# A change to a kernel

A Trainium2 kernel in raw Bass. Each change is traced through the code before it is run; then its result is given, and at the end why.

## The inputs

From the reference program:

~~~python
D_MODEL = 1024
BATCH = 1
SEQ = 256
DEPTH = 2
CHUNK = 64
HEAD_DIM = 64
ROPE_THETA = 10000.0
EPS = 1e-6
A_Q_HEADS = (D_MODEL // 2) // HEAD_DIM
A_KV_HEADS = A_Q_HEADS // 4
A_WINDOW = 128
A_PREV_CHUNKS = A_WINDOW // CHUNK
B_KEY_DIM = 128
B_VAL_DIM = 128
B_HEADS = (D_MODEL // 2) // B_VAL_DIM
B_BLOCK = 32
C_HEADS = D_MODEL // HEAD_DIM
C_PREV_CHUNKS = 8
REL_CLIP = 128
D_FF = 2816
CONV_WIDTH = 3
A_Q_DIM = A_Q_HEADS * HEAD_DIM
A_KV_DIM = A_KV_HEADS * HEAD_DIM
B_QK_DIM = B_HEADS * B_KEY_DIM
B_V_DIM = B_HEADS * B_VAL_DIM
EVEN_IN = A_Q_DIM + 2 * A_KV_DIM + 2 * B_QK_DIM + 2 * B_V_DIM
EVEN_MIX = A_Q_DIM + B_V_DIM
EVEN_SPLITS = (A_Q_DIM,
               A_Q_DIM + A_KV_DIM,
               A_Q_DIM + 2 * A_KV_DIM,
               A_Q_DIM + 2 * A_KV_DIM + B_QK_DIM,
               A_Q_DIM + 2 * A_KV_DIM + 2 * B_QK_DIM,
               A_Q_DIM + 2 * A_KV_DIM + 2 * B_QK_DIM + B_V_DIM)
C_DIM = C_HEADS * HEAD_DIM
ODD_IN = 3 * C_DIM
DEPTH_2 = 1
def setup_inputs(seed=0):
    out = dict(first_inputs(seed))
    for name, value in second_inputs(seed + 1).items():
        if name != "x":
            out[name + "_2"] = value
    return out
def setup_inputs(seed=0):
    import zlib
    import numpy as np
    out = dict(_drawn_inputs(seed))
    spreads = {}
    factors = {'even_sinks': 8.0,
     'hgrn_norm_w': 2.735,
     'ffn_conv_b': 3.299,
     'g_mix_2': 3.317,
     'b_forget_2': 40.728,
     'g_q_moba_2': 8.0,
     'g_k_moba_2': 8.0,
     'g_q_fox_2': 8.0,
     'g_k_fox_2': 8.0,
     'g_q_mem_2': 8.0,
     'g_k_mem_2': 8.0,
     'g_mem_2': 8.0,
     'g_ffn_2': 4.08}
    for name, (base, spread) in spreads.items():
        noise = np.random.default_rng([zlib.crc32(name.encode()), seed]).standard_normal(out[name].shape)
        drawn = base * np.exp(spread * noise) if base else spread * noise
        out[name] = jnp.asarray(drawn.astype(out[name].dtype))
    for name, factor in factors.items():
        out[name] = (out[name] * factor).astype(out[name].dtype)
    return out
~~~

## The kernel

This version passes the check below. Parts that the changes do not touch are left out, as marked.

~~~python
from contextlib import ExitStack
import numpy as np
import concourse.bass as bass
from concourse import mybir
F32 = mybir.dt.float32
F32R = mybir.dt.float32r
U32 = mybir.dt.uint32
ALU = mybir.AluOpType
ACT = mybir.ActivationFunctionType
AX = mybir.AxisListType
P = 128
S = 256
NT = S // P
D = 1024
# ... lines 15 to 17 left out
HD = 64
EPS = 1e-6
MASKED = -3.0e38
CHUNK = 64
BLK = 32
# ... lines 23 to 27 left out
STREAM = [
# ... lines 29 to 33 left out
    ("moba_qk", 8, 1, 1024), ("both_v", 8, 1, 1024), ("fox_qk", 8, 1, 1024), ("mem_q", 8, 1, 512), ("forget", 1, 8, 128),
    ("gates", 24, 8, 128), ("branches", 12, 4, 256), ("merge_out", 8, 1, 1024),
    ("lead2", 6, 4, 256), ("up2", 38, 8, 128), ("down2", 22, 1, 1024),
]
FIRST, COUNT, WIDTH, NK, COLS = {}, {}, [], {}, {}
for _name, _n, _k, _c in STREAM:
    FIRST[_name], COUNT[_name], NK[_name], COLS[_name] = len(WIDTH), _n, _k, _c
    WIDTH += [_k * _c] * _n
UNITS = len(WIDTH)
# ... lines 43 to 47 left out
DIST = {"up0": (1, 0), "up1": (1, 0), "up2": (1, 0), "odd_qk": (7, 1), "odd_out": (7, 1), "lead1": (7, 1),
        "gates": (7, 1), "branches": (7, 1), "merge_out": (7, 1), "lead2": (7, 1)}
STEP, LINE = 16, 128
LO_RING, HI_RING = RAW * UNIT + LINE + STEP, RAW * UNIT + LINE + 7 * STEP
def ring():
# ... lines 53 to 56 left out
    for n in range(UNITS):
        both, last_owner = [], -1
        for i, size in enumerate((HI_RING, LO_RING)):
# ... lines 60 to 63 left out
            rest = STEP * ((7, 0)[i] - DIST.get(names[n], (0, 0))[i]) % LINE
# ... lines 65 to 74 left out
AT, GIVER = ring()
# ... lines 76 to 80 left out
def constants():
    f = np.float32
    tok = np.arange(S, dtype=f)[:, None]
    inv = f(10000.0) ** (-np.arange(0, HD, 2, dtype=f) / f(HD))
    ang = tok * inv[None, :]
    inv2 = f(1.0) / (f(500000.0) ** (np.arange(8, dtype=f) * f(2.0) / f(16)))
    ang2 = tok * inv2[None, :]
    def by_tile(a):
        return a.reshape(NT, P, -1).transpose(1, 0, 2).reshape(P, -1)
    rope_a = np.concatenate([by_tile(np.cos(ang)), by_tile(np.sin(ang)), by_tile(-np.sin(ang))], 1)
    rope_m = np.concatenate([by_tile(np.cos(ang2)), by_tile(np.sin(ang2)), by_tile(-np.sin(ang2))], 1)
    q = np.arange(P)[:, None]
    k = np.arange(S)[None, :]
    def scores_mask(ok):
        return np.concatenate([np.where(ok(q, k[:, :P]), 0, MASKED), np.where(ok(q + P, k), 0, MASKED)], 1)
    window = scores_mask(lambda a, b: (b // CHUNK <= a // CHUNK) & (b // CHUNK >= a // CHUNK - 2))
    causal = scores_mask(lambda a, b: b <= a)
    m, l = np.arange(P)[:, None], np.arange(P)[None, :]
# ... lines 99 to 111 stand in the diff
        return list(w[:, cols].reshape(-1, P, len(cols)))
    def columns(w, cols, width=P):
        return [w[:, cols[c:c + width]].reshape(-1, P, width).transpose(1, 0, 2).reshape(P, -1) for c in range(0, len(cols), width)]
    def by_k(w):
        return [x[:, c:c + UNIT] for x in columns(w, r(w.shape[1]), 256) for c in (0, UNIT)]
    def up(w):
        return by_k(w[:, two[:LEADS * 256]]) + columns(w, two[LEADS * 256:])
    r = np.arange
    heads = np.concatenate([r(HD * x, HD * x + HD) for p in range(4) for x in (p, 4 + p)] + [r(512, 768)])
    two = np.concatenate([np.concatenate([r(P * j, P * j + P), FF + r(P * j, P * j + P)]) for j in range(KF)])
    pairs = np.concatenate([np.concatenate([r(P * j, P * j + P), D + r(P * j, P * j + P)]) for j in range(8)])
    even, odd, w2 = a["even_w_in"][0], a["odd_w_in"][0], a["w_in_2"][0]
    u = rows(even, heads) + columns(even, r(1280, 1792)) + columns(even, r(768, 1280))
    i = even[:, 1792:2304].reshape(4, 2, P, 512).transpose(0, 2, 1, 3).reshape(4, P, UNIT)
    u += list(i) + by_k(even[:, 2304:2816]) + by_k(a["w_mem_kv_2"][0])
    out = rows(a["even_w_out"][0], r(D))
    u += out[4:] + out[:4]
    u += up(a["ffn_w_up"][0]) + rows(a["ffn_w_down"][0], r(D))
    u += rows(odd, r(2048, 3072)) + columns(odd, pairs) + rows(a["odd_w_out"][0], r(D))
    u += up(a["ffn_w_up"][1]) + rows(a["ffn_w_down"][1], r(D))
# ... lines 132 to 138 stand in the diff
    u += rows(a["w_out_2"][0], r(D))
    u += up(np.concatenate([a["w_gate_2"][0], a["w_up_2"][0]], 1)) + rows(a["w_down_2"][0], r(D))
    weights = np.zeros((UNITS, P, UNIT), np.float32)
    for n, x in enumerate(u):
        weights[n, :, :x.shape[1]] = x
    nw = a["norm_w"]
    gains = np.stack([nw[0][0], a["g_mem_2"][0], *nw[0][1:], *nw[1], a["g_mix_2"][0], a["g_ffn_2"][0]])
    conv = np.concatenate([a["ffn_conv_w"], a["ffn_conv_b"][:, None]], 1)
    conv = conv.reshape(2, 4, KF, P).transpose(3, 0, 2, 1).reshape(P, 2 * KF * 4)
    head_gains = np.concatenate([a[x][0] for x in (
# ... lines 149 to 155 stand in the diff
    table[:, :CHUNK, S - CHUNK:] = MASKED
    return {
        "weights": weights, "first_gain": nw[0][0].reshape(KD, P).T, "gains": np.repeat(gains[:, None, :], P, 1), "conv": conv, "head_gains": head_gains, "rows_in": rows_in,
        "lb": lb, "hgrn_w": a["hgrn_norm_w"], "rel": table, "x": a["x"][0], "mem": a["mem_2"][0],
    }
def build(nc, dram, out):
    with ExitStack() as ctx:
        def sb(name, shape, dt=F32, stack=ctx):
            return stack.enter_context(nc.sbuf_tensor(name, [P, *shape], dt))
        sems = {}
        def sem(name):
            sems[name] = ctx.enter_context(nc.semaphore(name))
            return sems[name]
# ... lines 169 to 175 left out
        gain = sb("gain", [2, D])
# ... lines 177 to 186 left out
        causal = sb("causal", [384])
# ... lines 188 to 194 left out
        half = sb("half", [16])
        warm = sb("warm", [8])
        ss = sb("ss", [2, 2, 2])
        ms = sb("ms", [2, 2])
        rstd = sb("rstd", [2, 2])
        hs = sb("hs", [2, 16])
        hm = sb("hm", [2, 16])
        hr = sb("hr", [2, 16])
        top = sb("top", [20, 2])
        neg = sb("neg", [20, 2])
        tot = sb("tot", [20, 2])
# ... lines 206 to 212 stand in the diff
            h_lo = sb("h_lo", [KF, S], F32R, r)
            gate = sb("gate", [24, S], F32, r)
        with ExitStack() as r:
            q_t = sb("q_t0", [4, S], F32, r)
            k_t = sb("k_t0", [S], F32, r)
            qk = sb("qk0", [NT, 640], F32, r)
            rot = sb("rot0", [640], F32, r)
            va = sb("va", [NT, P], F32, r)
            hq = sb("hq", [HB, S], F32, r)
            hf = sb("hf", [HB, S], F32, r)
            hk = sb("hk", [HB, S], F32, r)
# ... lines 224 to 227 left out
            window = sb("window", [384], F32, r)
            keep = sb("keep", [S], F32, r)
# ... lines 230 to 247 left out
        with ExitStack() as r:
# ... lines 249 to 253 left out
            qc = sb("qc", [NT, 512], F32, r)
        ps = ctx.enter_context(nc.psum_tensor("ps", [P, 8, 512], F32))
        state = ([hf[:, 2 * i:2 * i + 2, :].rearrange("p a b -> p (a b)") for i in range(2)]
                 + [hk[:, 2 * i:2 * i + 2, :].rearrange("p a b -> p (a b)") for i in range(2)]
                 + [state_own[:, i].rearrange("p a b -> p (a b)") for i in range(3)])
        state = [s.rearrange("p (h e) -> p h e", h=HB) for s in state]
        m_hi = lo[:, LO_RING - (RAW - FEW) * UNIT:].rearrange("p (k s) -> p k s", s=S)
        m_lo = hi[:, HI_RING - (RAW - FEW) * UNIT:].rearrange("p (k s) -> p k s", s=S)
        def hi_at(n):
            return hi[:, AT[n][0]:AT[n][0] + UNIT]
        def lo_at(n):
            return lo[:, AT[n][1]:AT[n][1] + UNIT]
        def raw_at(n):
# ... lines 267 to 272 stand in the diff
        early_in, const_in, ident_in = sem("early_in"), sem("const_in"), sem("ident_in")
        x_in, x_half_in, mem_in = [sem("x_in0"), sem("x_in1")], sem("x_half_in"), [sem("mem_in0"), sem("mem_in1")]
        gain_in = [sem("gain_in0"), sem("gain_in1")]
        first_gain_in, input_weighed = sem("first_gain_in"), sem("input_weighed")
        bias_in = [sem(f"bias_in{i}") for i in range(4)]
        out_in, half_made = sem("out_in"), sem("half_made")
        hi_done, lo_done = sem("hi_done"), sem("lo_done")
        unit_used = sem("unit_used")
        tile_done = sem("tile_done")
        set_up = sem("set_up")
        scaled_ms, summed_ms, rooted = sem("scaled_ms"), sem("summed_ms"), sem("rooted")
# ... lines 284 to 287 left out
        scored, row_max, maxed, powed = sem("scored"), sem("row_max"), sem("maxed"), sem("powed")
# ... lines 289 to 296 left out
        mk_ready, mk_turned, mk_evac = sem("mk_ready"), sem("mk_turned"), sem("mk_evac")
        dve_sink, act_sink = sem("dve_sink"), sem("act_sink")
        roped, a_turned, a_evac = sem("roped"), sem("a_turned"), sem("a_evac")
        lb_sub, lb_sig, lb_done = sem("lb_sub"), sem("lb_sig"), sem("lb_done")
        qf_evac, f_done, ln_done, cum_done = sem("qf_evac"), sem("f_done"), sem("ln_done"), sem("cum_done")
        exp_done, last_done, exp3_done, dec_done = sem("exp_done"), sem("last_done"), sem("exp3_done"), sem("dec_done")
        hv_evac, gated = sem("hv_evac"), sem("gated")
        kend_turned, kend_evac, st_made, st_evac = sem("kend_turned"), sem("kend_evac"), sem("st_made"), sem("st_evac")
        kv_made, stated, o_made, hgrn_out = sem("kv_made"), sem("stated"), sem("o_made"), sem("hgrn_out")
        q_evac, k_evac, v_evac = (sem(x) for x in ("q_evac", "k_evac", "v_evac"))
        m_evac, v2_evac, f_evac, c_evac = sem("m_evac"), sem("v2_evac"), sem("f_evac"), sem("c_evac")
# ... lines 308 to 314 stand in the diff
        block = ctx.enter_context(nc.Block())
        ATT = {"a": (0, 8, HD), "c": (8, 16, HD), "m": (24, 8, HD), "f": (32, 8, HD), "x": (40, 4, P)}
        COLUMN = {"a": 0, "c": 0, "m": 0, "f": 8, "x": 16}
        def third_heads(k):
            n = 2 * k
            return [("m", n), ("m", n + 1)] if n < 8 else [("f", n - 8), ("f", n - 7)] if n < 16 else [("x", n - 16), ("x", n - 15)]
        def branch_y(part, b):
            if b == 2:
                return (h_hi, h_lo)[part][:, 16:20, :]
            return y_br[:, b, part]
        FEATURE_MAJOR = (3, 6, 8)
# ... lines 326 to 348 left out
        def scaled_count(a):
            return a + 1 - ATT["c"][0]
# ... lines 351 to 365 left out
        def _(sp):
            def gain_load(g):
                if g >= 3:
                    sp.wait_ge(weighed, half_count(g - 2, 1, 1))
                sp.dma_start(gain[:, g % 2, :], dram["gains"][g]).then_inc(gain_in[g % 2], 16)
            def bias_load(hh):
                if hh < 4:
                    sp.wait_ge(unit_used, last("down0"))
                else:
                    sp.wait_ge(row_max, ATT["c"][0] + hh - 3)
                sp.dma_start(bias[:, hh % 4, :], dram["rel"][hh]).then_inc(bias_in[hh % 4], 16)
            BIAS_AT = {last("down0") + RAW + 1: range(4)}
            for j in range(1, 7):
                BIAS_AT[FIRST["odd_qk"] + 2 * j + RAW + 2] = (2 * j + 2, 2 * j + 3)
            loads = [
                (rope_a[:, :, :, :].rearrange("p a t f -> p (a t f)"), dram["c_rope_a"]),
                (rows_in[:, :], dram["rows_in"].partition_broadcast(P)),
                (lb_in[:, :], dram["lb"]),
                (keep[:, :], dram["c_keep"]),
                (window[:, :], dram["c_window"]), (block_causal, dram["c_block"]),
                (hw[:, :], dram["hgrn_w"].partition_broadcast(P)),
                (head_gain[:, :], dram["head_gains"].partition_broadcast(P)),
# ... lines 388 to 397 stand in the diff
            for n in range(UNITS):
                if n == 1:
                    sp.dma_start(first_gain[:, :], dram["first_gain"]).then_inc(first_gain_in, 16)
                if n == 2:
                    sp.dma_start(h[:, 1, :], dram["x"][P:S, :]).then_inc(x_in[1], 16)
                if n == FEW:
                    gain_load(1)
                    for t in range(NT):
                        sp.dma_start(mem_x[:, t, :], dram["mem"][t * P:(t + 1) * P, :]).then_inc(mem_in[t], 16)
                for g in GAIN_AT.get(n, ()):
                    gain_load(g)
                if n >= FEW:
                    if GIVER[n] >= 0:
                        sp.wait_ge(unit_used, GIVER[n] + 1)
                    for dst, src in loads[2 * (n - FEW):2 * (n - FEW) + 2]:
# ... lines 413 to 418 stand in the diff
            for c in range(2):
                sp.wait_ge(resid, 20 + 2 + c + 1)
                sp.dma_start(out[P:S, 512 * c:512 * c + 512], h[:, 1, 512 * c:512 * c + 512]).then_inc(out_in, 16)
            sp.wait_ge(out_in, 48)
        @block.gpsimd
        def _(pool):
            pool.memset(half[:, :], -0.5).then_inc(set_up, 1)
            def root(*gains):
                for t in range(NT):
                    for g in gains:
                        n = norm_count(g, t)
                        if n == 1:
                            pool.wait_ge(set_up, 1)
                        if g < 2:
                            pool.wait_ge(squared, 2 * n)
                            pool.tensor_scalar(ms[:, g % 2, t:t + 1], ss[:, g % 2, t, 0:1], ss[:, g % 2, t, 1:2], EPS, ALU.add, ALU.add).then_inc(scaled_ms, 1)
# ... lines 435 to 438 left out
            def head_roots(i, nh, d):
                pool.wait_ge(head_sum, i + 1)
                pool.tensor_scalar(hm[:, i % 2, :nh], hs[:, i % 2, :nh], 1.0 / d, EPS, ALU.mult, ALU.add).then_inc(head_ms, 1)
# ... lines 442 to 453 left out
            pool.wait_ge(turned, 4)
            pool.wait_ge(gain_in[1], 16)
            for t in range(NT):
                pool.wait_ge(mem_in[t], 16)
                for c in range(2):
                    cols = slice(512 * c, 512 * c + 512)
                    pool.tensor_tensor(xhat[:, t, cols], mem_x[:, t, cols], gain[:, 1, cols], ALU.mult).then_inc(weighed, 1)
            root(1)
            pool.wait_ge(exp_done, 2)
            pool.wait_ge(key_made, 1)
# ... lines 464 to 470 stand in the diff
            for i in range(2):
                head_roots(i, 4, P)
            root(2, 3)
            low(0)
            root(4, 5)
            root(6, 7)
            low(1)
            root(8, 9)
            for i in (4, 5, 6, 7):
# ... lines 480 to 485 stand in the diff
        def _(act):
            done = [0]
            def round_unit(n):
                w = WIDTH[n]
                act.wait_ge(raw_in[n % RAW], 16 * (n // RAW + 1))
                act.activation(hi_at(n)[:, :w], raw_at(n)[:, :w], ACT.Copy).then_inc(hi_done, 1)
            def units(upto):
                while done[0] < upto:
                    round_unit(done[0])
                    done[0] += 1
# ... lines 496 to 504 left out
            def square_tokens(g, t, src, *waits):
                square(g, t, [src[:, t, 0:512], src[:, t, 512:D]], waits)
            def square_sum(g, t, p):
                square_tokens(g, t, h, (resid, 4 * p + 2 * t + 1), (resid, 4 * p + 2 * t + 2))
            def turned_hi(stage, base, dst, tiles=(0, 1)):
                for t in tiles:
                    for kh in range(2):
                        act.wait_ge(turned, turns_before(stage) + 2 * t + kh + 1)
                        act.activation(token_half(dst, kh, t), split4(bank(base + 2 * t + kh)), ACT.Copy).then_inc(y_hi_done, 1)
# ... lines 514 to 524 left out
            def head_square(i, src, nh, d):
                if i >= 2:
                    act.wait_ge(head_sum, i - 1)
                act.activation(head_junk(i)[:, :nh * d].rearrange("p (a b) -> p a b", a=nh), src, ACT.Square).then_inc(head_sq, 1)
            def exps(stage, hh):
                a, col = ATT[stage][0] + hh, COLUMN[stage] + hh
# ... lines 531 to 533 left out
                for t in range(NT):
                    c = slice(256 * t, 256 * t + 256) if stage == "x" else slice(P * t, P + 256 * t)
                    src = ps[:, a % 2, c] if stage == "x" else sc[:, a % 2, c]
                    e = act.activation(pr[:, a % 2, c], src, ACT.Exp, bias=neg[:, col, t:t + 1], accum_out=tot[:, col, t:t + 1])
                e.then_inc(powed, 1)
            def scale_probs(stage, hh):
                a, col = ATT[stage][0] + hh, COLUMN[stage] + hh
                act.wait_ge(sums_inverted, scaled_count(a))
                for t in range(NT):
                    c = slice(S * t, S * t + S) if stage == "x" else slice(P * t, P + S * t)
# ... lines 544 to 605 left out
            for t in range(NT):
                act.wait_ge(rooted, norm_count(1, t))
                for c in range(2):
                    act.wait_ge(weighed, half_count(1, t, c))
                    cols = slice(512 * c, 512 * c + 512)
# ... lines 611 to 645 left out
            def fill_copy(p):
                act.wait_ge(unit_used, FIRST["fill"] + 2 * p + 2)
                dst = (hg, mk, mv)[p // 2][:, :, 256 * (p % 2):256 * (p % 2) + 256]
                act.activation(dst, bank(6).rearrange("p (t c) -> p t c", t=NT), ACT.Copy).then_inc(fill_evac, 1)
# ... lines 650 to 679 left out
            def out_hi(e):
                act.wait_ge(mixed, ATT["c"][0] + 4 * e + 4)
# ... lines 682 to 725 left out
            for t in range(NT):
                act.activation(qc[:, t, :], bank(2 * t), ACT.Copy).then_inc(c_evac, 1)
            units(last("mem_q") + 4)
            for t in range(NT):
                act.wait_ge(head_sum, 7 + t)
                act.wait_ge(c_evac, t + 1)
                head_square(8 + t, qc[:, t, :].rearrange("p (a b) -> p a b", a=4), 4, P)
            def gate_copy(u):
                act.wait_ge(unit_used, FIRST["gates"] + 2 * u + 2)
                act.activation(gate[:, 2 * u:2 * u + 2, :].rearrange("p a b -> p (a b)"), bank(6 + u % 2), ACT.Copy).then_inc(gate_evac, 1)
            def heads_copy(first, n, dst, q_tiles, base):
                for b in range(n):
                    kh, t = b % 2, b // 2
                    act.wait_ge(heads_turned, first + b + 1)
                    act.activation(token_half(dst, kh, t), split4(bank(base + b)), ACT.Copy,
# ... lines 741 to 746 left out
            units(FIRST["gates"] + 6)
            heads_copy(4, 4, qkf_t, 4, 2)
            gate_copy(1)
            for k in range(10):
                units(FIRST["gates"] + 2 * k + 8)
                for stage, hh in third_heads(k):
                    exps(stage, hh)
                if k == 0:
                    for t in range(NT):
                        act.wait_ge(heads_turned, 8 + t + 1)
                        act.activation(qc_t[:, :, t * P:(t + 1) * P], split4(bank(4 + t)), ACT.Copy, scale=P ** -0.5).then_inc(heads_evac, 1)
                if k == 1:
                    act.wait_ge(forget, 1)
# ... lines 760 to 791 left out
            assert done[0] == UNITS
        @block.tensor
        def _(pe):
            def wait_unit(n):
                pe.wait_ge(lo_done, n + 1)
            def tokens_unit(name, n, t, base, y, splits, lo_last=False, y_lo_at=None):
                yh, yl = y
                k, tok = n - FIRST[name], slice(t * P, (t + 1) * P)
                for i, (x, w) in enumerate(((yh, hi_at), (yl, hi_at), (yh, lo_at)) if lo_last else ((yh, hi_at), (yh, lo_at), (yl, hi_at))):
# ... lines 801 to 804 left out
                    for half_, (c0, cw) in enumerate(splits):
# ... lines 806 to 808 left out
            def last_unit(y):
                n, k = UNITS - 1, COUNT["down2"] - 1
# ... lines 811 to 815 left out
            def tokens_by(name, base, y, splits=((0, 512), (512, 512)), entry=None, stage=None, before_last=lambda: None, needs=None, turn_next=lambda: None):
# ... lines 817 to 819 left out
                def by_tile(first, count, leads, is_tail):
# ... lines 821 to 835 left out
                    for n in range(first, first + count):
# ... lines 837 to 841 left out
                        if n == UNITS - 1:
# ... lines 843 to 863 left out
            def features_of(n, outs, y, nk=KD, cols=P, stage=None):
                pe.wait_ge(lo_done, n + 1)
                yh, yl = y
                for f, dst in enumerate(outs):
                    for k in range(nk):
                        if stage is not None and k % 4 == 0:
                            pe.wait_ge(y_lo_done, 4 * stage + 3 + k // 4)
                        at = slice(k * cols + f * P, k * cols + (f + 1) * P)
                        for w, x, first, final in ((hi_at, yh, True, False), (hi_at, yl, False, False), (lo_at, yh, False, True)):
                            mm = pe.matmul(dst, w(n)[:, at], x(k), start=first and k == 0, stop=final and k == nk - 1)
                return mm
            def features_pair(n, dst):
                pe.wait_ge(lo_done, n + 1)
                for k in range(KD):
                    at = slice(k * P, (k + 1) * P)
                    pe.matmul(dst, hi_at(n)[:, at], y_both[:, :, k, :], start=k == 0, stop=False)
                    mm = pe.matmul(dst[:, 0:S], lo_at(n)[:, at], y_hi[:, k, :], start=False, stop=k == KD - 1)
# ... lines 881 to 883 left out
            def turn(stage, src, base, t, ready, count):
                for kh in range(2):
                    pe.wait_ge(ready, 2 * count - 1 + kh if ready is normed else count)
                    for kk in range(4):
                        mm = pe.transpose(ps[:, base + 2 * t + kh, kk * P:(kk + 1) * P],
                                          src[:, t, (4 * kh + kk) * P:(4 * kh + kk + 1) * P], ident[:, :])
# ... lines 890 to 900 left out
            def turn_heads(src, t, c0, b, signal, n=4):
                for kk in range(n):
                    mm = pe.transpose(ps[:, b, kk * P:(kk + 1) * P], src[:, t, c0 + kk * P:c0 + (kk + 1) * P], ident[:, :])
                mm.then_inc(signal, 1)
            def operands(stage, hh):
                if stage == "a":
                    g, p = hh // 4, hh % 4
                    r = slice(64 * g, 64 * g + 64)
# ... lines 909 to 911 left out
                r = slice(64 * (hh % 2), 64 * (hh % 2) + 64)
                if stage == "c":
                    return q1_t[r, hh // 2, :], k1_t[r, hh // 2, :], lambda kt: v1[:, kt, hh * HD:(hh + 1) * HD]
                tile = qkm_t if stage == "m" else qkf_t
                off = 0 if stage == "m" else 512
                return tile[r, hh // 2, :], tile[r, 4 + hh // 2, :], lambda kt: v2[:, kt, off + hh * HD:off + (hh + 1) * HD]
            def place(hh, t):
                return ps[:, 4 + t, hh * HD:(hh + 1) * HD]
            def scores(stage, hh):
                a = ATT[stage][0] + hh
                q, k, _ = operands(stage, hh)
                if a >= 2:
                    pe.wait_ge(powed if stage == "x" and hh >= 2 else row_max, a - 1)
                for t in range(NT):
# ... lines 926 to 935 stand in the diff
                if stage == "a":
                    pe.wait_ge(powed, a + 1)
                else:
                    pe.wait_ge(probs_scaled, scaled_count(a))
                if a >= 2:
                    pe.wait_ge(probs_copied, a - 1)
                for i in range(4 if stage == "x" else 3):
                    to = (0, 2, 1, 3)[i] if stage == "x" else i
                    mm = pe.transpose(ps[:, 2 + a % 2, to * P:(to + 1) * P], pr[:, a % 2, i * P:(i + 1) * P], ident[:, :])
                mm.then_inc(probs_turned, 1)
            def mix(hh):
# ... lines 947 to 954 left out
            def mix_pair(stage, p):
                a = ATT[stage][0] + 2 * p
                pe.wait_ge(probs_copied, a + 2)
                dst = mixed_bank(p)[:, p % 2, :]
                for kt in range(NT):
                    for i in range(2):
                        _, _, v = operands(stage, 2 * p + i)
                        mm = pe.matmul(dst[HD * i:HD * i + HD, kt * P:S], v(kt), pt[:, (a + i) % 2, S * kt:S * kt + (S, P)[kt]],
# ... lines 963 to 965 left out
            def mix_memory(hh):
                a = ATT["x"][0] + hh
# ... lines 968 to 1006 left out
            def fill(first, a, b):
                for i, k in ((first + step // KD, step % KD) for step in range(a, b)):
# ... lines 1009 to 1012 left out
                    n, c = FIRST["fill"] + 2 * p + k // 4, slice(256 * (k % 4), 256 * (k % 4) + 256)
# ... lines 1014 to 1020 left out
            def kv(b):
                if b:
                    pe.wait_ge(stated, b)
                r = slice(BLK * (b % 4), BLK * (b % 4) + BLK)
# ... lines 1025 to 1028 left out
            def hgrn(t):
                for hh in range(HB):
                    cols = slice(hh * P, (hh + 1) * P)
# ... lines 1032 to 1039 left out
            def even_part(u, t):
                n, k, tok = FIRST["even_out"] + u, (u + 4) % 8, slice(t * P, (t + 1) * P)
# ... lines 1042 to 1057 left out
            for t in range(NT):
                tok = slice(t * P, (t + 1) * P)
# ... lines 1060 to 1089 left out
            pe.wait_ge(row_max, 8)
# ... lines 1091 to 1111 left out
            def feed_forward(layer, stage, base, turn_next=lambda: None):
                up = FIRST[f"lead{layer}"]
                def lead(t):
                    tok = slice(t * P, (t + 1) * P)
                    for j in range(LEADS):
                        for half_ in range(2):
# ... lines 1118 to 1127 left out
                            for i, (x, w) in enumerate(order):
# ... lines 1129 to 1132 left out
                                for kk in range(4):
                                    k, c = 4 * half_ + kk, slice(256 * kk, 256 * kk + 256)
# ... lines 1135 to 1178 left out
            def out_part(k, t):
                n, tok = FIRST["odd_out"] + k, slice(t * P, (t + 1) * P)
# ... lines 1181 to 1215 left out
            pe.wait_ge(row_max, ATT["c"][0] + 16)
# ... lines 1217 to 1231 left out
            def gate_unit(u):
                if u >= 2:
                    pe.wait_ge(gate_evac, u - 1)
                for f in range(2):
                    n = FIRST["gates"] + 2 * u + f
                    features_of(n, [ps[:, 6 + u % 2, f * S:(f + 1) * S]], of_tiles(Y)).then_inc(unit_used, 1)
            pe.wait_ge(v2_evac, 2)
            n = FIRST["forget"]
# ... lines 1240 to 1242 left out
            for b in range(4):
                pe.wait_ge(m_ready, b // 2 + 1)
                turn_heads(qkm, b // 2, 512 * (b % 2), 2 + b, heads_turned)
            gate_unit(0)
            pe.wait_ge(heads_evac, 4)
            for b in range(4):
                pe.wait_ge(f_ready, b // 2 + 1)
                turn_heads(qkf, b // 2, 512 * (b % 2), 2 + b, heads_turned)
            gate_unit(1)
            pe.wait_ge(heads_evac, 8)
            pe.wait_ge(z_done, 1)
            def turn_pairs(k):
                for stage, hh in third_heads(k):
                    turn_probs(stage, hh)
            def mix_heads(heads):
                for stage, hh in heads:
                    if stage == "x":
                        mix_memory(hh)
# ... lines 1261 to 1268 stand in the diff
                    for t in range(NT):
                        pe.wait_ge(c_ready, t + 1)
                        turn_heads(qc, t, 0, 4 + t, heads_turned)
                if k == 2:
                    pe.wait_ge(heads_evac, 10)
                if k:
                    turn_pairs(k - 1)
                if k in (6, 8):
                    pe.wait_ge(br_lo, k // 2 - 2)
                if k >= 2:
# ... lines 1279 to 1301 left out
        def _(dve):
# ... lines 1303 to 1311 left out
            def link(ins):
                links[0] += 1
                ins.then_inc(dve_link, 1)
# ... lines 1315 to 1317 left out
            def weigh(g, t, halves, order=(0, 1), waits=None):
                if t == 0:
                    gain_wait(g)
                for i, c in enumerate(order):
                    if waits is not None:
                        dve.wait_ge(*waits[i])
                    cols = slice(512 * c, 512 * c + 512)
                    dve.tensor_tensor(xhat[:, t, cols], halves[c], gain[:, g % 2, cols], ALU.mult).then_inc(weighed, 1)
            def norm(g, r, t, src):
                if r == 1:
                    dve.wait_ge(turned, 2 * t + 2)
                weigh(g, t, [src[:, t, 0:512], src[:, t, 512:D]])
                scale(g, t)
            def scale(g, t):
                dve.wait_ge(rooted, norm_count(g, t))
                for c in range(2):
                    dve.wait_ge(weighed, half_count(g, t, c))
                    cols = slice(512 * c, 512 * c + 512)
                    dve.tensor_scalar(xhat[:, t, cols], xhat[:, t, cols], rstd[:, g % 2, t:t + 1], None, ALU.mult).then_inc(normed, 1)
            def turned_lo(stage, base, dst, dst_hi, tiles=(0, 1)):
                for t in tiles:
                    for kh in range(2):
                        dve.wait_ge(y_hi_done, 4 * stage + 2 * t + kh + 1)
                        dve.tensor_tensor(token_half(dst, kh, t), split4(bank(base + 2 * t + kh)),
                                          token_half(dst_hi, kh, t).bitcast(F32), ALU.subtract).then_inc(y_lo_done, 1)
            def mean_square(g, t):
                dve.wait_ge(squared, 2 * norm_count(g, t))
                dve.tensor_scalar(ms[:, g % 2, t:t + 1], ss[:, g % 2, t, 0:1], ss[:, g % 2, t, 1:2], EPS, ALU.add, ALU.add).then_inc(summed_ms, 1)
            def weigh_product(g, t, base, *ready):
                weigh(g, t, [bank(base[t]), bank(base[t] + 1)], (1, 0), [ready, (squared, 2 * norm_count(g, t) - 1)])
            def add_product(g, p, t):
# ... lines 1349 to 1351 left out
                for c in range(2):
                    cols = slice(512 * c, 512 * c + 512)
                    dve.scalar_tensor_tensor(h[:, t, cols], xhat[:, t, cols], rstd[:, g % 2, t:t + 1], h[:, t, cols],
                                             ALU.mult, ALU.add).then_inc(resid, 1)
# ... lines 1356 to 1374 left out
            def add_residual(name, base, t):
                for c in range(2):
# ... lines 1377 to 1380 left out
                    cols = slice(512 * c, 512 * c + 512)
                    dve.tensor_tensor(h[:, t, cols], bank(base + 2 * t + c), h[:, t, cols], ALU.add).then_inc(resid, 1)
                dve.wait_ge(resid, 4 * (4 + (name == "down2")) + 2 * t + 2)
            def head_sums(i, nh, d):
                dve.wait_ge(head_sq, i + 1)
                dve.tensor_reduce(hs[:, i % 2, :nh], head_junk(i)[:, :nh * d].rearrange("p (a b) -> p a b", a=nh),
                                  AX.X, ALU.add).then_inc(head_sum, 1)
            def head_scale(i, out_, src, nh, d):
                dve.wait_ge(head_root, i + 1)
                link(dve.tensor_tensor(out_, src, hr[:, i % 2, :nh].rearrange("p (a b) -> p a b", b=1).to_broadcast([P, nh, d]), ALU.mult))
            def head_gains(out_, nh, d, off):
                g = head_gain[:, off:off + d].rearrange("p (a b) -> p a b", a=1).to_broadcast([P, nh, d])
                return dve.tensor_tensor(out_, out_, g, ALU.mult)
            def heads_view(ap, d):
                return ap.rearrange("p (a b) -> p a b", b=d)
            def scores_max(stage, hh):
                a, col = ATT[stage][0] + hh, COLUMN[stage] + hh
                dve.wait_ge(scored, a + 1)
                if a >= 2:
                    dve.wait_ge(powed, a - 1)
                if stage == "x":
                    dve.tensor_reduce(top[:, col, :], ps[:, a % 2, :].rearrange("p (t k) -> p t k", t=NT), AX.X, ALU.max).then_inc(row_max, 1)
# ... lines 1403 to 1411 stand in the diff
                        ins = dve.tensor_tensor_reduce(sc[:, a % 2, c], ps[:, a % 2, c], add, 1.0, init, ALU.add, ALU.max,
                                                       top[:, col, t:t + 1])
                    ins.then_inc(row_max, 1)
                dve.wait_ge(row_max, a + 1)
                dve.tensor_scalar(neg[:, col, :], top[:, col, :], -1.0, None, ALU.mult).then_inc(maxed, 1)
            def probs_copy(stage, hh):
                a = ATT[stage][0] + hh
                n = 512 if stage == "x" else 384
                dve.wait_ge(probs_turned, a + 1)
                if a >= 2:
                    dve.wait_ge(mixed, a - 1)
# ... lines 1423 to 1430 left out
            def sums_inverse(stage, hh):
                a, col = ATT[stage][0] + hh, COLUMN[stage] + hh
                dve.wait_ge(powed, a + 1)
                dve.reciprocal(rec[:, col, :], tot[:, col, :]).then_inc(sums_inverted, 1)
            def feed_forward(layer):
# ... lines 1436 to 1440 left out
                for j in range(KF):
                    x, v = (up_place(j, 0), up_place(j, 1)) if j < LEADS else (pr[:, j % 2, 0:S], pr[:, j % 2, S:])
                    if j >= LEADS:
                        p = pr[:, j % 2, :].rearrange("p (a b) -> p a b", a=2)
                        dve.wait_ge(low_part, sums(layer, j))
                        dve.tensor_tensor(p, both_parts(j, 0), p, ALU.add).then_inc(summed, 1)
                        dve.wait_ge(summed, sums(layer, j))
                        units(up + ahead(j) - 1)
                    if layer < 2:
                        c = sc[:, j % 2, :S]
                        dve.wait_ge(conv_begun, J0 + j + 1)
                        link(dve.scalar_tensor_tensor(c[:, 1:S], x[:, 0:S - 1], conv[:, layer, j, 1:2], c[:, 1:S], ALU.mult, ALU.add))
                        dve.scalar_tensor_tensor(c[:, 2:S], x[:, 0:S - 2], conv[:, layer, j, 0:1], c[:, 2:S],
                                                 ALU.mult, ALU.add).then_inc(conv_done, 1)
# ... lines 1455 to 1468 left out
            def scale_input(t):
                dve.wait_ge(x_in[t], 16)
                dve.wait_ge(rooted, norm_count(0, t))
                for c in range(2):
                    cols = slice(512 * c, 512 * c + 512)
# ... lines 1474 to 1503 left out
            dve.tensor_scalar(lb[:, 1, :], lb[:, 0, :], -1.0, 1.0, ALU.mult, ALU.add).then_inc(lb_done, 1)
            dve.wait_ge(unit_used, last("even_a"))
            for t in range(NT):
# ... lines 1507 to 1515 left out
                dve.tensor_tensor(qk[:, t, :], qk[:, t, :], rot[:, :], ALU.add).then_inc(roped, 1)
# ... lines 1517 to 1521 left out
            for hh in range(HB):
                ins = dve.tensor_scalar(hf[:, hh, :], hf[:, hh, :], lb[:, 1, hh:hh + 1], lb[:, 0, hh:hh + 1], ALU.mult, ALU.add)
            ins.then_inc(affine, 1)
# ... lines 1525 to 1527 left out
            for hh in range(HB):
                ins = dve.tensor_tensor_scan(hc[:, hh, :], keep[:, :], hf[:, hh, :], 0.0, ALU.mult, ALU.add)
            ins.then_inc(cum_done, 1)
            dve.wait_ge(cum_done, 1)
            blocks = whole(hc).rearrange("p (n l) -> p n l", l=BLK)
            dve.tensor_tensor(whole(hf).rearrange("p (n l) -> p n l", l=BLK), blocks[:, :, BLK - 1:BLK].to_broadcast([P, HB * NBLK, BLK]),
                              blocks, ALU.subtract).then_inc(last_done, 1)
            units(FIRST["even_i"] + 3)
            dve.wait_ge(exp_done, 2)
            dve.wait_ge(exp3_done, 1)
            dve.tensor_tensor(whole(hc), whole(hk), whole(hf), ALU.mult).then_inc(dec_done, 1)
            units(FIRST["fill"] + 2)
            dve.wait_ge(unit_used, last("even_i"))
            for t in range(NT):
# ... lines 1542 to 1548 stand in the diff
            decay = whole(he).rearrange("p (h n l) -> p h n l", h=HB, l=BLK)
            dve.wait_ge(dec_done, 3)
            def new_state(b):
                dve.wait_ge(kv_made, b + 1)
                kv = split4(bank(7))
                if b == 0:
                    dve.tensor_copy(state[0], kv).then_inc(stated, 1)
                    return
                dve.wait_ge(stated, b)
                for hh in range(HB):
                    ins = dve.scalar_tensor_tensor(state[b][:, hh, :], state[b - 1][:, hh, :], decay[:, hh, b, BLK - 1:BLK],
                                                   kv[:, hh, :], ALU.mult, ALU.add)
                ins.then_inc(stated, 1)
# ... lines 1562 to 1570 left out
            for hh in range(8):
# ... lines 1572 to 1582 left out
                if hh == 7:
                    even_lo(1, 0, 1)
                    dve.wait_ge(maxed, 8)
                    dve.tensor_tensor(snk, neg[:, 0:8, :], rows_in[:, 0:8].rearrange("p (a b) -> p a b", b=1).to_broadcast([P, 8, 2]),
                                      ALU.add).then_inc(dve_sink, 1)
# ... lines 1588 to 1592 left out
            link(dve.tensor_tensor(tot[:, 0:8, :], tot[:, 0:8, :], esnk, ALU.add))
# ... lines 1594 to 1645 left out
            for t in range(NT):
# ... lines 1647 to 1659 left out
                dve.tensor_tensor(x1, w[0], w[1], ALU.add)
                dve.tensor_tensor(x2, w[2], w[3], ALU.add).then_inc(m_ready, 1)
# ... lines 1662 to 1671 left out
            units(FIRST["forget"] + 1)
            for t in range(NT):
# ... lines 1674 to 1677 left out
                units(FIRST["gates"] + t + 1)
            dve.wait_ge(unit_used, FIRST["forget"] + 1)
            link(dve.tensor_scalar(fz[:, 0, :], ps[:, 1, 0:S], lb_in[:, 8:9], None, ALU.add))
            dve.scalar_tensor_tensor(fz[:, 1, :], fz[:, 0, :], -1.0, fz[:, 0, :], ALU.mult, ALU.max).then_inc(forget, 1)
            dve.tensor_scalar(fz[:, 4, :], fz[:, 0, :], -1.0, 0.0, ALU.mult, ALU.max).then_inc(z_done, 1)
# ... lines 1683 to 1685 left out
            for t in range(NT):
                v = heads_view(qc[:, t, :], P)
                head_scale(8 + t, v, v, 4, P)
                head_gains(v, 4, P, 256).then_inc(c_ready, 1)
            def branch_lo(i):
                rows = slice(2 * (i % 2), 2 * (i % 2) + 2)
# ... lines 1692 to 1694 left out
            units(FIRST["gates"] + 6)
            for k in range(10):
# ... lines 1697 to 1702 left out
                units(FIRST["gates"] + 2 * k + 7)
                for stage, hh in now:
                    sums_inverse(stage, hh)
                units(FIRST["gates"] + 2 * k + 8)
                if k in (4, 6, 8):
                    branch_lo(k // 2 - 2)
                if k == 2:
                    dve.wait_ge(forget_l, 1)
                    dve.wait_ge(z_done, 1)
                    dve.tensor_tensor(nlf, fz[:, 4, :], fz[:, 3, :], ALU.add).then_inc(nlf_ready, 1)
                    dve.wait_ge(nlf_ready, 1)
                    dve.tensor_tensor_scan(ncum[:, :], ones[:, :], nlf, 0.0, ALU.mult, ALU.add).then_inc(ncum_done, 1)
# ... lines 1715 to 1722 left out
            for u in range(6):
# ... lines 1724 to 1731 left out
                src = two_banks(2 * c)
                g = gate[:, 8 * b + 4 * c:8 * b + 4 * c + 4, :].rearrange("p a b -> p (a b)")
                m = m_sum[:, 4 * c:4 * c + 4, :].rearrange("p a b -> p (a b)")
                if b == 0:
                    dve.tensor_tensor(m, src, g, ALU.mult).then_inc(br_used, 1)
                else:
                    dve.tensor_tensor(g, src, g, ALU.mult).then_inc(br_used, 1)
                    dve.wait_ge(br_used, u + 1)
                    dve.tensor_tensor(m, m, g, ALU.add).then_inc(br_sum, 1)
# ... lines 1741 to 1759 left out
            assert done[0] == UNITS
_OUT = (1, S, D)
def kernel(**inputs):
# ... lines 1763 to 1765 left out
    arrays = {**lay_out({k: np.asarray(v) for k, v in inputs.items()}), **constants()}
    arrays = {k: np.ascontiguousarray(v) for k, v in arrays.items()}
    dram = {k: nc.dram_tensor(f"in_{k}", v.shape, mybir.dt.from_np(v.dtype), kind="ExternalInput").ap() for k, v in arrays.items()}
    out = nc.dram_tensor("out", (S, D), F32, kind="ExternalOutput").ap()
    build(nc, dram, out)
    got = run_bass_kernel_spmd(nc, [{f"in_{k}": v for k, v in arrays.items()}], core_ids=[0])
    return got.results[0]["out"].reshape(_OUT)
~~~

## The check

Each version is built for the chip and then run in the instruction-level simulator with its race detector on. The run must end, and the outputs must be finite and agree with the reference within bounds. A version can fail by a data race, a semaphore race, a deadlock, NaN or inf, wrong values, a read of memory that it has not written, or a refusal by the build. The simulator fills memory that was never written with NaN and refuses most reads of bytes that still belong to an earlier tile. The race detector takes semaphore waits and drains, with what follows from them, as order. Queue order serves between TensorE's matmuls and transposes, except in the row-tile case below; on another engine it does not order a compute instruction's write after an earlier compute instruction's read, whatever the distance. It also counts as data races, when nothing orders them, two engines on one PSUM bank and 32-partition quadrant, reads included; two matmuls from different row tiles of one tiling mode into one bank and quadrant; and two Pool instructions in which different Q7 cores both read or both write the same 16 partitions, the cores being counted from each operand's start partition. A wait on an engine's compute instruction covers its earlier compute instructions. Most reads of SBUF or PSUM bytes last written under another tensor's name are refused, padding included.

## Change 1, to the kernel above

~~~diff
--- before.py
+++ after.py
@@ -99,13 +99,10 @@
     block_causal = ((m // BLK == l // BLK) & (m <= l)).astype(np.uint32)
     keep = np.ones((P, S), f)
     keep[:, ::BLK] = 0
-    pick = np.zeros((P, 8, P), f)
-    for h in range(8):
-        pick[h, h], pick[64 + h, h] = 1, 1
     return {
         "c_ident": np.eye(P, dtype=f), "c_rope_a": rope_a.astype(f), "c_rope_m": rope_m.astype(f),
         "c_window": window.astype(f), "c_causal": causal.astype(f), "c_block": block_causal,
-        "c_keep": keep, "c_pick": pick.reshape(P, 8 * P),
+        "c_keep": keep,
     }
 def lay_out(a):
     def rows(w, cols):
@@ -132,7 +129,7 @@
     u += rows(w2, r(1024)) + rows(w2, np.concatenate([r(1024, 1536), r(2560, 3072)]))
     u += rows(w2, r(1536, 2560)) + rows(w2, r(3080, 3592))
     forget = np.zeros((D, P), np.float32)
-    forget[:, 0:8] = forget[:, 64:72] = w2[:, 3072:3080]
+    forget[:, 0:8] = w2[:, 3072:3080]
     u += columns(forget, r(P)) + columns(w2, 3592 + r(3072))
     for name in ("w_br_moba_2", "w_br_fox_2", "w_br_mem_2"):
         u += columns(a[name][0], r(1024), 256)
@@ -149,7 +146,7 @@
         "g_q_moba_2", "g_k_moba_2", "g_q_fox_2", "g_k_fox_2", "g_q_mem_2", "g_k_mem_2")])[None]
     rows_in = a["even_sinks"]
     forget_b = np.zeros((P, 1), np.float32)
-    forget_b[0:8, 0] = forget_b[64:72, 0] = a["b_forget_2"][0]
+    forget_b[0:8, 0] = a["b_forget_2"][0]
     lb = np.concatenate([a["hgrn_lb_logits"].reshape(2, HB, P).transpose(2, 0, 1).reshape(P, 2 * HB), forget_b], 1)
     table = np.pad(a["odd_rel_bias"][0][:, ::-1], ((0, 0), (127, 128)), mode="edge")
     table = np.stack([table[:, P - 1 - q:P - 1 - q + S] for q in range(P)], 1)
@@ -206,7 +203,7 @@
         rec = sb("rec", [20, 2])
         snk, esnk = top[:, 8:16, :], tot[:, 8:16, :]
         ncum = sb("ncum", [S])
-        pick = sb("pick", [8, P])
+        ncum_low = sb("ncum_low", [4, S])
         first_gain = sb("first_gain", [KD])
         with ExitStack() as r:
             h_hi = sb("h_hi", [KF, S], F32R, r)
@@ -267,6 +264,10 @@
             return raw[:, AT[n][1]:AT[n][1] + UNIT]
         fz = gate[:, 17:22, :]
         nlf = gate[:, 22, :]
+        ncum_high = gain[:, 1, :].rearrange("p (a b) -> p a b", b=S)
+        ncum_kept = nc.dram_tensor("ncum_kept", (8, S), F32, kind="Internal").ap()
+        ncum_rows = [ncum_low[:, i, :] for i in range(4)] + [ncum_high[:, i, :] for i in range(4)]
+        fox_mask = qc[:, :, 0:384]
         qc_t = xhat[:, 0, :].rearrange("p (a b) -> p a b", a=4)
         m_sum = xhat[:, :, :].rearrange("p t n -> p (t n)").rearrange("p (k s) -> p k s", s=S)
         raw_in = [sem(f"raw_in{i}") for i in range(RAW)]
@@ -308,7 +309,9 @@
         m_ready, f_ready, c_ready, nlf_ready = sem("m_ready"), sem("f_ready"), sem("c_ready"), sem("nlf_ready")
         forget, forget_e, forget_l = sem("forget"), sem("forget_e"), sem("forget_l")
         heads_turned, heads_evac = sem("heads_turned"), sem("heads_evac")
-        k_copied, ncum_done, z_done = sem("k_copied"), sem("ncum_done"), sem("z_done")
+        ncum_done, z_done = sem("ncum_done"), sem("z_done")
+        ncum_in, fox_masked = sem("ncum_in"), sem("fox_masked")
+        ncum_out = sem("ncum_out")
         gate_evac, gate_sig = sem("gate_evac"), sem("gate_sig")
         br_hi, br_lo, br_used = sem("br_hi"), sem("br_lo"), sem("br_used")
         br_sum, merged_hi, merged_lo = sem("br_sum"), sem("merged_hi"), sem("merged_lo")
@@ -388,10 +391,10 @@
                 (conv[:, :, :, :].rearrange("p a b c -> p (a b c)"), dram["conv"]),
                 (causal[:, :], dram["c_causal"]),
                 (rope_m[:, :, :, :].rearrange("p a t f -> p (a t f)"), dram["c_rope_m"]),
-                (pick[:, :, :].rearrange("p a b -> p (a b)"), dram["c_pick"]),
             ]
             GAIN_AT = {FIRST["fill"] + 4: (2, 3), FIRST["up0"] + 10: (4, 5), FIRST["odd_qk"] + 4: (6, 7), FIRST["up1"] + 10: (8, 9),
                        FIRST["both_v"] + 6: (10,)}
+            NCUM_AT = next(n for n in range(UNITS) if GIVER[n] >= FIRST["gates"] + 9)
             sp.dma_start(h[:, 0, 0:512], dram["x"][0:P, 0:512]).then_inc(x_half_in, 16)
             sp.dma_start(h[:, 0, 512:D], dram["x"][0:P, 512:D]).then_inc(x_in[0], 16)
             sp.dma_start(ident[:, :], dram["c_ident"]).then_inc(ident_in, 16)
@@ -413,6 +416,13 @@
                         sp.dma_start(dst, src).then_inc(early_in if n < FEW + 2 else const_in, 16)
                 for hh in BIAS_AT.get(n, ()):
                     bias_load(hh)
+                if n == NCUM_AT:
+                    sp.wait_ge(ncum_done, 1)
+                    sp.dma_start(ncum_kept, ncum[0:8, :]).then_inc(ncum_out, 16)
+                    sp.wait_ge(ncum_out, 16)
+                    for i, dst in enumerate((ncum_low, ncum_high)):
+                        src = ncum_kept[4 * i:4 * i + 4, :].rearrange("a b -> (a b)").partition_broadcast(P)
+                        sp.dma_start(dst[:, :, :].rearrange("p a b -> p (a b)"), src).then_inc(ncum_in, 16)
                 sp.dma_start(raw_at(n)[:, :WIDTH[n]], dram["weights"][n][:, :WIDTH[n]]).then_inc(raw_in[n % RAW], 16)
             sp.wait_ge(resid, 20 + 2)
             sp.dma_start(out[0:P, :], h[:, 0, :]).then_inc(out_in, 16)
@@ -464,7 +474,7 @@
             pool.wait_ge(qf_evac, 4)
             pool.tensor_tensor(whole(hd), whole(hk), whole(hd), ALU.mult).then_inc(dec_done, 1)
             pool.tensor_tensor(whole(hq), whole(hq), whole(he), ALU.mult).then_inc(dec_done, 1)
-            pool.wait_ge(const_in, 16 * 8)
+            pool.wait_ge(const_in, 16 * 7)
             pool.wait_ge(hg_evac, 1)
             for t in range(NT):
                 pool.tensor_tensor(hg[:, t, :], hg[:, t, :], hw[:, :], ALU.mult).then_inc(gated, 1)
@@ -480,6 +490,15 @@
                 head_roots(i, 16, HD)
             for i in (8, 9):
                 head_roots(i, 4, P)
+            pool.wait_ge(heads_turned, 10)
+            pool.wait_ge(ncum_in, 16 * 2)
+            for hh in range(8):
+                if hh >= 2:
+                    pool.wait_ge(row_max, ATT["f"][0] + hh - 1)
+                for t in range(NT):
+                    c = slice(P * t, P + S * t)
+                    ins = pool.tensor_tensor(fox_mask[:, hh % 2, c], causal[:, c], ncum_rows[hh][:, :P + P * t], ALU.add)
+                ins.then_inc(fox_masked, 1)
             root(10)
             low(2)
         @block.scalar
@@ -926,10 +945,7 @@
                     n = S if stage == "x" else P * (t + 1)
                     c0 = S * t if stage == "x" else P * t
                     dst = ps[:, a % 2, c0:c0 + n]
-                    mm = pe.matmul(dst, q[:, t * P:(t + 1) * P], k[:, :n], start=True, stop=stage != "f")
-                    if stage == "f":
-                        r = slice(64 * (hh % 2), 64 * (hh % 2) + 64)
-                        mm = pe.matmul(dst, pick[r, hh, :], ncum[r, :n], start=False, stop=True)
+                    mm = pe.matmul(dst, q[:, t * P:(t + 1) * P], k[:, :n], start=True, stop=True)
                 mm.then_inc(scored, 1)
             def turn_probs(stage, hh):
                 a = ATT[stage][0] + hh
@@ -1261,8 +1277,6 @@
                     elif hh % 2 == 0:
                         mix_pair(stage, hh // 2)
             for k in range(10):
-                if k == 4:
-                    pe.wait_ge(ncum_done, 1)
                 for stage, hh in third_heads(k):
                     scores(stage, hh)
                 if k == 0:
@@ -1403,9 +1417,11 @@
                 else:
                     if stage == "c":
                         dve.wait_ge(bias_in[hh % 4], 16 * (hh // 4 + 1))
+                    if stage == "f":
+                        dve.wait_ge(fox_masked, hh + 1)
                     for t in range(NT):
                         c = slice(P * t, P + S * t)
-                        add = {"a": window[:, c], "m": causal[:, c], "f": causal[:, c]}.get(stage)
+                        add = {"a": window[:, c], "m": causal[:, c], "f": fox_mask[:, hh % 2, c]}.get(stage)
                         if stage == "c":
                             add = bias[:, hh % 4, (P if t == 0 else 0):S]
                         init = rows_in[:, hh:hh + 1] if stage == "a" else MASKED
@@ -1542,7 +1558,7 @@
                 dve.tensor_copy(hv[:, t, :], bank(4 + t)).then_inc(hv_evac, 1)
             mask = block_causal.rearrange("p (a b) -> p a b", a=1).to_broadcast([P, HB, P])
             dve.wait_ge(set_up, 3)
-            dve.wait_ge(const_in, 16 * 8)
+            dve.wait_ge(const_in, 16 * 7)
             for t in range(NT):
                 dve.wait_ge(st_made, t + 1)
                 dve.copy_predicated(s_t[:, t, :, :], mask, split4(bank(2 + t))).then_inc(st_evac, 1)
~~~

### Trace

1. The diff, hunk by hunk.
- constants: drops `pick` and `c_pick`.
- lay_out: `forget` and `forget_b` lose the copy in columns and rows 64:72.
- build: `pick` [8, P] goes, `ncum_low` [4, S] comes.
- Views: `ncum_high` over `gain[:, 1, :]`, `fox_mask` over `qc`, DRAM `ncum_kept` (8, S), and the list `ncum_rows`.
- Semaphores: `k_copied` goes; `ncum_in`, `fox_masked` and `ncum_out` come.
- SP: one load fewer, `NCUM_AT`, a store of `ncum` and two broadcast loads.
- Pool: `const_in` at 7, and a loop making `fox_mask`.
- PE: the `pick` matmul and the `ncum_done` wait at `k == 4` go.
- DVE: waits `fox_masked`, adds `fox_mask` instead of `causal`, and waits `const_in` at 7.

2. Space. `pick` took 8·128·4 = 4096 bytes per partition and `ncum_low` takes 4·256·4 = 4096. Growth is zero; the other names are views or DRAM.

3. Count of `const_in`. The list is rope_a, rows_in, lb, keep, window, block, hw, head_gain, conv, causal, rope_m: 11 loads, two per unit from n = FEW. n = FEW and FEW+1 put four on `early_in`; seven remain for `const_in`, so 16·7 is the full total. `causal` is among them, and Pool has passed that wait before it reads `causal`.

4. Forget heads. `forget[:, 0:8]` puts the eight heads on output partitions 0 to 7, with biases on rows 0:8. `ncum[0:8, :]` is exactly those rows. Rows 64:72 fed only the removed `pick[r, hh, :]`, `ncum[r, :n]` pair for odd heads. No printed reader remains.

5. The trip through DRAM. SP waits `ncum_done` 1, set by the scan that writes `ncum`. It stores 8×256 floats, waits `ncum_out` 16, then loads rows 0:4 and 4:8, 1024 floats each, into views of 1024 floats on 128 partitions. The Trainium skill's DMA page says only the completion semaphore orders a DMA reading what an earlier one wrote; `sp.wait_ge(ncum_out, 16)` is that wait. Both loads raise `ncum_in`, and the only wait is for 32, their sum, so neither load can stand in for the other.

6. Does `ncum_high` overwrite a live gain? There are 1+1+3+4+2 = 11 gains, 0 to 10. Slot 1 last holds g = 9; g = 10 goes to slot 0. DVE reads g = 9 in `weigh`, after its gain wait, long before the scan on the same engine. A wait on `ncum_done` covers those earlier DVE reads, and the load of g = 9 through them. Nothing later loads slot 1, so bytes and name stay valid.

7. Can SP stop too early and starve the machine? `NCUM_AT` is the first n with `GIVER[n] >= gates+9`. The scan sits at DVE's k = 2, after `units(FIRST["gates"] + 12)`, so units through gates+11 must already be loaded. A giver precedes its taker by about the ring length: gate units are UNIT wide and the ring holds RAW of them. RAW − FEW is at least 2, since `m_hi` and `m_lo` fit there with 8·256 floats each, so n is near gates+9+RAW, beyond gates+11 for any RAW of 3 or more. RAW's value is left out, but FEW of at least 1 already gives 3. SP's own giver wait needs gate unit 4 (gates+8, gates+9). `gate_unit` 0 and 1 precede the loop and ten remain for ten trips, which places unit 4 near k = 2; that call is not printed. No wait leads from the scan back to a later weight.

8. Pool loop against `qc`. `heads_turned` reaches 4+4+2 = 10 only after PE's last transposes of `qc` at k = 0. DVE's scaling precedes them by `c_ready`, and ACT's squares precede that through the head sums. First writes of `fox_mask` are thus ordered after every earlier reader. Shapes: t = 0 uses columns 0:128 with 128 values of ncum; t = 1 uses 128:384 with 256. 384 fits in 512.

9. Slot reuse. For hh = 2 Pool waits `row_max` 32+2−1 = 33, reached when f head 0 (a = 32) has been reduced. For hh = 7 it waits 38, head 5 (a = 37), the former owner of slot 1. DVE waits `fox_masked` hh+1, whose increment follows the t = 1 instruction and covers t = 0. Head 0 and head 1 need no slot wait, so the cycle Pool–DVE starts. All Pool operands begin at partition 0, so no two cores meet on 16 partitions; both inputs are SBUF.

10. Could the longer life of `qc` meet another region tile? Lines 249 to 253 are left out, so offsets cannot be stated. The FFN's use of `h_hi` and `h_lo` is far later; `branch_y(…, 2)` is the memory branch, which follows x heads at k = 8 and 9, after DVE's last fox reduction at k = 7, where `dve.wait_ge(row_max, a + 1)` closes the read. `gate` is written throughout the loop; its slots 0:4 and 17:23 were already live beside `qc`. An overlap with other gate slots is not shown.

11. The removed PE wait. It also ordered ACT's overwrite of `fz` and `nlf` (gate 17 to 22) after DVE's reads. `gate_copy(8)` is the first to write gate 17, after a PE unit near k = 6. PE's scores at k = 5 wait `row_max` 33, set by f head 0 at DVE's k = 4, behind the scan at k = 2. The order survives by that longer chain.

12. Scores and values. PE now writes with `start=True, stop=True`, one matmul per t, so the bits are cleared and data overwritten as the PSUM page of the Trainium skill describes. DVE adds causal + ncum[k], the same term `pick` added; masked entries stay near −3e38, finite. One input is PSUM and one SBUF, within VectorE's limit of one tensor input from PSUM. Only the rounding order changes.

13. Weighing. No printed line yields a fault. The riskiest access is Pool's write into `qc` as `fox_mask`, closed by `pool.wait_ge(heads_turned, 10)` and the `row_max` wait; the remaining doubt is hidden region offsets and gate order. The forecast is a pass.

Verdict before the run: it passes the check (chance of passing: 83 in 100).

### Result

The version passed the check. It also gave the right result on a Trainium2 chip.

## Why change 1 passed

A near version deadlocked:

~~~text
DeadlockException: Deadlock detected!
simulate(): machine quiescent with 52 timeline(s) still parked — deadlock:
  core 0 I-10189: parked on SemWait { wait: SyncWait { sync_type: semaphore, id: 111, ant_name: Some("const_in"), wait_mode: sem_ge_imm, wait_value: Some(128), wait_reg: None }, receive_overhead_ns: 11 }
  core 0 I-1211: parked on SemWait { wait: SyncWait { sync_type: semaphore, id: 151, ant_name: Some("maxed"), wait_mode: sem_ge_imm, wait_value: Some(1), wait_reg: None }, receive_overhead_ns: 8 }
[cut]
~~~

From that version to this one:

~~~diff
--- before.py
+++ after.py
@@ -475,5 +475,5 @@
             pool.tensor_tensor(whole(hd), whole(hk), whole(hd), ALU.mult).then_inc(dec_done, 1)
             pool.tensor_tensor(whole(hq), whole(hq), whole(he), ALU.mult).then_inc(dec_done, 1)
-            pool.wait_ge(const_in, 16 * 8)
+            pool.wait_ge(const_in, 16 * 7)
             pool.wait_ge(hg_evac, 1)
             for t in range(NT):
@@ -1559,5 +1559,5 @@
             mask = block_causal.rearrange("p (a b) -> p a b", a=1).to_broadcast([P, HB, P])
             dve.wait_ge(set_up, 3)
-            dve.wait_ge(const_in, 16 * 8)
+            dve.wait_ge(const_in, 16 * 7)
             for t in range(NT):
                 dve.wait_ge(st_made, t + 1)
~~~

The change removes one constant load, `dram["c_pick"]`, and that is where it could most easily break. The `loads` list falls from 12 entries to 11. Units FEW and FEW+1 issue two each on `early_in`, so 7 remain for `const_in`, which ends at 16·7 = 112. The rule comes from the code: a `wait_ge` above the sum of all increments never opens. Both waiters, Pool before `hg` and DVE before `copy_predicated`, now say `16 * 7`, the exact total.

The near version kept `16 * 8` in both places. Its message shows `const_in` parked at wait value 128, which 112 cannot reach. It does not name the engine of I-10189. The other printed line waits for `maxed` 1, an increment that DVE makes in `scores_max`; it is likely a consequence of DVE standing still.

The new traffic also holds. `sp.wait_ge(ncum_out, 16)` separates the store from the two loads, as the Trainium skill's DMA page requires. `ncum_in` at 32 is the sum of both loads. Pool enters `qc` after `heads_turned` 10 and reuses a slot only after `row_max` passes that slot's former reader. The chip run also gave the right result.

The trace in hindsight. The forecast was right. Step 3 decided it: 11 loads, four on `early_in`, seven on `const_in`, so `16 * 7` is met; that is the very count the near version had wrong. One clause of step 10 claims too much: it says that `gate` slots 17:23 were already live beside `qc`, but slot 22 (`nlf`) is first written under DVE's `if k == 2:`, two trips after the trip in which PE last transposes `qc`, so the old version does not show those two side by side. Step 7 rests partly on left-out lines (RAW, FEW, the body of `ring()`, the call of `gate_unit` in the loop) and its "near gates+9+RAW" is an estimate; the pass and the chip run settle that SP does not starve the machine. Step 10 left region offsets and `gate` order open; the pass shows no overlap that the simulator caught, and the chip gave right values. Step 13 named the write into `qc` as riskiest, where the near run points at the `const_in` count, which step 3 had closed.

To carry over. When a change drops a load from a list whose completions share one semaphore, recount the total that semaphore can reach and compare it with every wait on it, on every engine.
